# A change to a kernel

A Trainium2 kernel in raw Bass. Each change is traced through the code before it is run; then its result is given, and at the end why.

## The inputs

From the reference program:

~~~python
D_MODEL = 1024
BATCH = 1
SEQ = 256
DEPTH = 2
DEC_BATCH = 8
DEC_SEQ = 8
PAST_LEN = 1024
PAGE_SIZE = 128
N_MIXERS = 2
N_SWA_LAYERS = (DEPTH + 1) // 2
N_GLA_LAYERS = DEPTH // 2
SWA_HEAD_DIM = 64
SWA_HEADS = D_MODEL // SWA_HEAD_DIM
SWA_KV_HEADS = SWA_HEADS // 4
SWA_GROUP = SWA_HEADS // SWA_KV_HEADS
WINDOW = 128
SWA_BLOCK = 128
ROPE_THETA = 10000.0
GLA_HEADS = 4
GLA_KEY_DIM = D_MODEL // 2
GLA_VAL_DIM = D_MODEL
GLA_DK = GLA_KEY_DIM // GLA_HEADS
GLA_DV = GLA_VAL_DIM // GLA_HEADS
GLA_GATE_RANK = 16
GLA_GATE_NORMALIZER = 16.0
GLA_CHUNK = 64
N_EXPERTS = 64
TOP_K = 8
N_GROUPS = 8
TOPK_GROUPS = 4
EXPERT_FF = D_MODEL // 4
SHARED_FF = EXPERT_FF
ROUTED_SCALE = 2.5
MOE_BLOCK = 128
NORM_EPS = 1e-6
kernel_name = "hybrid_swa_gla_moe_adaln_step"
_drawn_inputs = setup_inputs
def setup_inputs(seed: int = 0) -> dict:
    key = jax.random.key(seed)
    ks = iter(jax.random.split(key, 40))
    f32 = jnp.float32
    def nrm(shape, scale):
        return jax.random.normal(next(ks), shape, f32) * scale
    D = D_MODEL
    qkv_w = (SWA_HEADS + 2 * SWA_KV_HEADS) * SWA_HEAD_DIM
    gla_in = 2 * GLA_KEY_DIM + 2 * GLA_VAL_DIM
    return {
        "x_prompt": nrm((BATCH, SEQ, D), 1.0),
        "x_sample": nrm((DEC_BATCH, DEC_SEQ, D), 1.0),
        "c_prompt": nrm((BATCH, D), 1.0),
        "c_sample": nrm((DEC_BATCH, D), 1.0),
        "cache_swa_k": nrm((N_SWA_LAYERS, DEC_BATCH, WINDOW, SWA_KV_HEADS, SWA_HEAD_DIM), 1.0),
        "cache_swa_v": nrm((N_SWA_LAYERS, DEC_BATCH, WINDOW, SWA_KV_HEADS, SWA_HEAD_DIM), 1.0),
        "state_gla": nrm((N_GLA_LAYERS, DEC_BATCH, GLA_HEADS, GLA_DK, GLA_DV), 0.5),
        "norm_mix_g": 1.0 + nrm((DEPTH, D), 0.05),
        "norm_ffn_g": 1.0 + nrm((DEPTH, D), 0.05),
        "final_g": 1.0 + nrm((D,), 0.05),
        "ada_w": nrm((DEPTH, D, 6 * D), 0.5 * D ** -0.5),
        "ada_b": nrm((DEPTH, 6 * D), 0.02),
        "swa_wqkv": nrm((N_SWA_LAYERS, D, qkv_w), D ** -0.5),
        "swa_sinks": nrm((N_SWA_LAYERS, SWA_HEADS), 0.5),
        "swa_wo": nrm((N_SWA_LAYERS, SWA_HEADS * SWA_HEAD_DIM, D), (SWA_HEADS * SWA_HEAD_DIM) ** -0.5),
        "gla_win": nrm((N_GLA_LAYERS, D, gla_in), D ** -0.5),
        "gla_wa1": nrm((N_GLA_LAYERS, D, GLA_GATE_RANK), D ** -0.5),
        "gla_wa2": nrm((N_GLA_LAYERS, GLA_GATE_RANK, GLA_KEY_DIM), GLA_GATE_RANK ** -0.5),
        "gla_ba": nrm((N_GLA_LAYERS, GLA_KEY_DIM), 0.1),
        "gla_norm_g": 1.0 + nrm((N_GLA_LAYERS, GLA_DV), 0.05),
        "gla_wo": nrm((N_GLA_LAYERS, GLA_VAL_DIM, D), GLA_VAL_DIM ** -0.5),
        "moe_router": nrm((DEPTH, D, N_EXPERTS), D ** -0.5),
        "moe_bias": nrm((DEPTH, N_EXPERTS), 0.01),
        "moe_wg": nrm((DEPTH, N_EXPERTS, D, EXPERT_FF), D ** -0.5),
        "moe_wu": nrm((DEPTH, N_EXPERTS, D, EXPERT_FF), D ** -0.5),
        "moe_wd": nrm((DEPTH, N_EXPERTS, EXPERT_FF, D), EXPERT_FF ** -0.5),
        "shared_wg": nrm((DEPTH, D, SHARED_FF), D ** -0.5),
        "shared_wu": nrm((DEPTH, D, SHARED_FF), D ** -0.5),
        "shared_wd": nrm((DEPTH, SHARED_FF, D), SHARED_FF ** -0.5),
    }
def setup_inputs(seed=0):
    import zlib
    import numpy as np
    out = dict(_drawn_inputs(seed))
    spreads = {}
    factors = {'swa_sinks': 7.515}
    for name, (base, spread) in spreads.items():
        noise = np.random.default_rng([zlib.crc32(name.encode()), seed]).standard_normal(out[name].shape)
        drawn = base * np.exp(spread * noise) if base else spread * noise
        out[name] = __import__('jax').numpy.asarray(drawn.astype(out[name].dtype))
    for name, factor in factors.items():
        out[name] = (out[name] * factor).astype(out[name].dtype)
    return out
~~~

## The kernel

This version passes the check below. Parts that the changes do not touch are left out, as marked.

~~~python
from contextlib import ExitStack
import concourse.bass as bass
import numpy as np
from concourse import mybir
F32 = mybir.dt.float32
F32R = mybir.dt.float32r
BF16 = mybir.dt.bfloat16
I32 = mybir.dt.int32
ALU = mybir.AluOpType
ACT = mybir.ActivationFunctionType
AX = mybir.AxisListType
P = 128
D = 1024
KC = D // P
SEQ = 256
DB, DT = 8, 8
NS = DB * DT
# ... lines 18 to 22 left out
G = HEADS // KVH
GH, DK, DV = 4, 128, 256
NE, FF = 64, 256
NGRP = 8
NGU, NDN = 5, 5
# ... lines 28 to 30 left out
GUW, DNW = 4096, 2048
# ... lines 32 to 53 left out
PASSES = pass_plan()
NP = len(PASSES)
# ... lines 56 to 166 left out
class Flag:
# ... lines 168 to 173 left out
    def wait(self, eng, n=None):
        n = self.n if n is None else n
        if n > 0:
            eng.wait_ge(self.h, n)
def decoder_step(nc, a, debug=None):
    with ExitStack() as ctx:
        names = {}
        def sb(name, shape, dt=F32, c=ctx):
            names[name] = names.get(name, -1) + 1
            return c.enter_context(nc.sbuf_tensor(f"s_{name}_{names[name]}", shape, dt))
        def sem(name):
            return ctx.enter_context(nc.semaphore(name))
        def flag(name):
            return Flag(sem(name))
        pair = [ctx.enter_context(nc.psum_tensor(f"banks{i}", [P, 2, 512], F32)) for i in range(2)]
        bank = [pair[i // 2][:, i % 2, :] for i in range(4)]
        ybank = ctx.enter_context(nc.psum_tensor("ybank", [P, 2, 512], F32))
        bank += [ybank[:, 0, :], ybank[:, 1, :]]
# ... lines 192 to 270 left out
        def root(act, i, b):
            act.wait_ge(N["sum_psum"], 2 * i + 2)
            act.copy(part_of[i], b[:, 0:T]).then_inc(N["part_full"], 1)
# ... lines 274 to 294 left out
        def chunk_normed(eng, i, k):
            eng.wait_ge(N["h_full"], KC * i + k + 1)
        def normed(eng, i):
            eng.wait_ge(N["h_full"], KC * (i + 1))
            eng.wait_ge(N["hs_full"], i + 1)
# ... lines 300 to 365 left out
        def ada_copy(act, n):
            act.wait_ge(item_used.h, ada_used[n])
            act.copy(asb[n % 2][:, :], ada_bank(n)[:, :]).then_inc(A["copied"], 1)
# ... lines 369 to 386 left out
        def front():
# ... lines 388 to 391 left out
            with ExitStack() as c:
# ... lines 393 to 469 left out
                def _(pe):
# ... lines 471 to 536 left out
                    def scores(u):
                        kind, x, ch = units_[u]
                        nh, nk = shape(u)
                        bk = pair[u % 2]
# ... lines 541 to 608 left out
                def _(act):
# ... lines 610 to 621 left out
                    def token_out(g):
# ... lines 623 to 629 left out
                        for x in range(2 if g == 3 else 1):
# ... lines 631 to 637 left out
                            last = act.copy(o, i_)
# ... lines 639 to 642 left out
                    def turned_out(f):
# ... lines 644 to 647 left out
                        if part_ < 2 and t == 2:
                            last = act.copy(qs[:, :, part_, :, :].rearrange("p b g t -> p g b t"),
                                            b.rearrange("p (g x) -> p g x", x=P)[:, :, 0:NS].rearrange("p g (b t) -> p g b t", t=DT))
                        elif part_ < 2:
                            last = act.copy(qT[:, 4 * part_:4 * part_ + 4, t0:t0 + tn], b.rearrange("p (j t) -> p j t", t=P)[:, :, 0:tn])
                        else:
                            last = act.copy(kT[:, :, t0:t0 + tn], b.rearrange("p (j t) -> p j t", t=P)[:, 0:2, 0:tn])
# ... lines 655 to 667 left out
                    for i in range(U + 3):
# ... lines 669 to 678 left out
                        if 2 <= i < U + 2:
# ... lines 680 to 685 left out
                            if nh == 2:
                                j = nk // P
                                last = act.copy(pT[u % 2].rearrange("p (h j) t -> p h j t", h=2)[:, :, 0:j, :],
                                                b.rearrange("p (h j t) -> p h j t", h=2, t=P)[:, :, 0:j, :])
                            else:
                                act.copy(pT[u % 2][:, 0, :], b[:, 0:P])
                                last = act.copy(pT[u % 2][0:NS, 1, :], b[0:NS, P:2 * P])
# ... lines 693 to 696 left out
                def _(dve):
# ... lines 698 to 738 left out
                    for i in range(U + 3):
                        if i == 2:
                            rope(2)
                        if i < U:
                            kind, x, ch = units_[i]
                            nh, nk = shape(i)
                            bk, s, q = pair[i % 2], sc[i % 3], st[:, i % 3, :, :]
# ... lines 746 to 769 left out
                            dve.wait_ge(F["o_psum"], u + 1)
                            if kind == "prompt":
                                last = dve.tensor_copy(oT[:, ch, P * x:P * x + P], b[:, 0:P])
                            else:
                                last = dve.tensor_copy(oT[:, :, SEQ + DT * x:SEQ + DT * x + DT], b[:, 0:64].rearrange("p (c t) -> p c t", t=DT))
                            last.then_inc(F["o_out"], 1)
                        if i - 1 in AT_SLOT:
                            ada_mod(dve, AT_SLOT[i - 1])
                out_projection(1, wo_slots, oT, mod[0][:, 16:24, :], mod[0][:, 32:40, :], mod[0][:, 24:32, :], lambda dve: None)
                for eng in (block.scalar, block.vector, block.gpsimd):
                    eng(lambda e: stored.wait(e))
        def gla():
# ... lines 782 to 788 stand in the diff
                s0_in = [sem(f"gla_state_in{h}") for h in range(GH)]
                qk = sb("qk", [P, 8, T], c=c)
                work = sb("work", [P, 3, D], c=c)
                flat = work[:, :, :].rearrange("p t d -> p (t d)")
                vt = work
                ke = [flat[:, 512 * i:512 * i + 512].rearrange("p (c i j) -> p c i j", c=2, j=64) for i in range(2)]
                qe = flat[:, 1024:2048].rearrange("p (h t) -> p h t", h=GH)
                koff = flat[:, 2048:2560].rearrange("p (h n j) -> p h n j", h=GH, n=2)
                qoff = flat[:, 2560:3072].rearrange("p (h n j) -> p h n j", h=GH, n=2)
                s0b = [sb(f"s0{i}", [P, DB, DV], c=c) for i in range(2)] + [hbuf[:, 0:DB * DV].rearrange("p (b e) -> p b e", b=DB)]
                s0 = [s0b[0], s0b[1], s0b[2], s0b[0]]
                kd = sb("kd", [P, GH, 2, P], c=c)
# ... lines 801 to 811 left out
                eb = qi = g_
# ... lines 813 to 822 left out
                def _(pool):
                    pool.wait_ge(S["acc_out"], 2)
# ... lines 825 to 862 left out
                def _(pe):
# ... lines 864 to 873 left out
                    for n in range(8):
# ... lines 875 to 877 left out
                        if n >= 3:
                            pe.wait_ge(G["qk_full"], n - 2)
# ... lines 880 to 884 left out
                        else:
                            last.then_inc(G["qk_psum"], 1)
                def used_by(n):
                    return (item_used.h, item_used.n - (1 if n < 4 else 0)) if n % 4 == 3 else (G["qk_psum"], n - n // 4 + 1)
# ... lines 889 to 891 left out
                def _(pe):
                    pe.wait_ge(G["qk_full"], 7)
                    r_groups = token_major(pe, (4, 5), ("r_psum", "r_full"))
                    for g in range(5):
# ... lines 896 to 898 left out
                        for u in (2 * g, 2 * g + 1):
                            h, n = order_u[u]
                            pe.wait_ge(G["ke_full"], u + 1)
# ... lines 902 to 913 left out
                    for h in range(GH):
                        pe.matmul(bank[6][0:NS, NS * h:NS * h + NS], ks[:, h, :], qi[:, h, SEQ:T], start=True, stop=True)
# ... lines 916 to 918 left out
                    pe.wait_ge(G["r_full"], 5)
# ... lines 920 to 950 left out
                    def prompt(u):
# ... lines 952 to 959 left out
                        if n:
                            pe.matmul(o[:, 0:DV], qi[:, h, P:2 * P], sp_[:, h, :], start=False, stop=True)
# ... lines 962 to 981 left out
                def _(act):
                    act.wait_ge(G["a1_psum"], 1)
                    act.copy(a1T[:, :], bank[7][:, 0:T]).then_inc(G["a1_full"], 1)
# ... lines 985 to 991 left out
                    def qk_out(n):
                        act.wait_ge(*qk_seen[n])
                        act.activation(qk[:, n, :], qk_bank[n % 3][:, 0:T], ACT.Copy, scale=DK ** -0.5 if n < 4 else 1.0).then_inc(G["qk_full"], 1)
                    def ke_exps(u):
# ... lines 996 to 1005 left out
                        last.then_inc(G["ke_exp"], 1)
# ... lines 1007 to 1009 left out
                    act.activation(eb[:, :, :], b_[:, :, :], ACT.Exp)
                    act.activation(ks[:, :, :], b_[:, :, SEQ:T], ACT.Exp, scale=-1.0)
                    act.wait_ge(G["diff_full"], 1)
                    for x in (qe, kd[:, :, :, :], koff, qoff):
                        act.activation(x, x, ACT.Exp)
                    act.activation(kds[:, :, :], kds[:, :, :], ACT.Exp).then_inc(G["decay_full"], 1)
# ... lines 1016 to 1019 left out
                    for g in range(4):
                        for u in (2 * g, 2 * g + 1):
                            act.wait_ge(G["at_psum"], u + 1)
                            act.copy(kdt[:, u, :], bank[4 + u % 2][:, 0:P]).then_inc(G["kdt_full"], 1)
                            if u + 2 < 8:
                                ke_exps(u + 2)
                    act.wait_ge(G["r_full"], 5)
# ... lines 1027 to 1052 left out
                    for k in range(KC):
                        act.wait_ge(G["oT_psum"], k + 1)
                        act.activation(qk[:, k, :], bank[k % 2][:, 0:T], ACT.Copy, scale=vt2[:, V2_GN + k % 2:V2_GN + k % 2 + 1]).then_inc(G["oT_full"], 1)
                @block.vector
                def _(dve):
# ... lines 1058 to 1076 left out
                    dve.tensor_tensor(kds[:, :, :].rearrange("p h (b t) -> p h b t", t=DT), bs[:, :, :, DT - 1:DT].to_broadcast([P, GH, DB, DT]), bs,
                                      ALU.subtract)
                    dve.wait_ge(G["scan_step"], 3)
                    dve.tensor_tensor(qe.rearrange("p h (x j) -> p h x j", j=16), b_[:, :, 0:SEQ].rearrange("p h (x j) -> p h x j", j=16),
                                      refs[:, :, :, :].rearrange("p h n x -> p h (n x)").unsqueeze(3).to_broadcast([P, GH, 16, 16]),
                                      ALU.subtract).then_inc(G["diff_full"], 1)
                    dve.wait_ge(G["decay_full"], 1)
                    dve.tensor_copy(ebl[:, :, 0], eb[:, :, SEQ - 1])
                    dve.tensor_copy(ebl[:, :, 1:9], eb[:, :, SEQ:T].rearrange("p h (b t) -> p h b t", t=DT)[:, :, :, DT - 1]).then_inc(G["scan_step"], 1)
                    dve.wait_ge(G["scan_step"], 4)
                    dve.wait_ge(G["qk_full"], 4)
                    q2 = qk[:, 0:4, 0:SEQ].rearrange("p h (n t) -> p h n t", n=2)
# ... lines 1089 to 1095 stand in the diff
                        kk = qk[:, 4 + h, P * n:P * n + P].rearrange("p (c j) -> p c j", c=2).unsqueeze(2).to_broadcast([P, 2, 4, 64])
                        dve.tensor_tensor(ke[u % 2], ke[u % 2], kk, ALU.mult).then_inc(G["ke_full"], 1)
                    dve.wait_ge(G["qk_full"], 8)
                    dve.tensor_tensor(kd[:, :, :, :], kd[:, :, :, :], k2, ALU.mult)
                    dve.tensor_tensor(koff, koff, k2[:, :, :, 0:64], ALU.mult)
                    ke_mult(0)
                    ke_mult(1)
                    dve.tensor_tensor(kds[:, :, :], kds[:, :, :], qk[:, 4:8, SEQ:T], ALU.mult)
                    dve.tensor_tensor(ks[:, :, :], ks[:, :, :], qk[:, 4:8, SEQ:T], ALU.mult)
                    def token_out(dst, g, seen, full):
                        b = bank[g % 2]
                        dve.wait_ge(*seen)
# ... lines 1108 to 1114 left out
                    for g in range(5):
                        token_out(rs, g, (G["r_psum"], g + 1) if g < 4 else (item_used.h, gates["r"]), "r_full")
# ... lines 1117 to 1128 left out
                    def keys_by_row(i):
# ... lines 1130 to 1135 left out
                        dve.tensor_copy(qz[i % 2][:, :, :].rearrange("p c (d x) -> p c d x", x=40)[:, :, :, 0:8],
                                        qi[:, h, SEQ:T].rearrange("p (c d t) -> p c d t", c=2, d=4)).then_inc(G["km_full"], 1)
# ... lines 1138 to 1193 left out
                    for h in (1, 2, 3):
                        store_state(h, h)
                    pool.wait_ge(G["s0_out"], 64)
                out_projection(3, gwo_slots, qk, mod[1][:, 16:24, :], mod[1][:, 32:40, :], mod[1][:, 24:32, :],
                               lambda dve: dve.wait_ge(G["s0_out"], 64))
                for eng in (block.scalar, block.vector):
                    @eng
                    def _(e):
                        e.wait_ge(G["s0_out"], 64)
                        stored.wait(e)
        LOAD_ORDER = [r for experts in PASSES for r, _ in experts]
        pass_of = {r: p for p, experts in enumerate(PASSES) for r, _ in experts}
# ... lines 1206 to 1212 stand in the diff
        dn_count, last_dn = [0], [None] * NDN
        gu_of, dn_of = {}, {}
        def expert_slots(l):
            for r in LOAD_ORDER:
                s = units[0] % NGU
                units[0] += 1
                d = dn_count[0] % NDN
                dn_count[0] += 1
                slot_in[s].n += 32
                down_in[d].n += 16
                gu_of[(l, r)] = (s, slot_in[s].n, last_item[s])
                dn_of[(l, r)] = (d, down_in[d].n, last_dn[d])
                last_item[s] = (S["gu_full"], l * NP + pass_of[r] + 1)
                last_dn[d] = (S["y_full"], 2 * (l * NP + pass_of[r] + 1))
        def expert_stream(l, dn_ring):
            wg, wu, wd = a["moe_wg"][l], a["moe_wu"][l], a["moe_wd"][l]
            @block.sync
            def _(sp):
                sp.wait_ge(S["order_full"], l + 1)
                for r in LOAD_ORDER:
# ... lines 1233 to 1241 left out
                    sp.dma_start(dn_ring[:, d, :], wd[e].rearrange("(p f) n -> p (f n)", p=P)).then_inc(down_in[d].h, 16)
# ... lines 1243 to 1252 left out
        def moe(l):
            with ExitStack() as c:
                dn_ring = sb("dn_ring", [P, NDN, DNW], c=c)
                expert_slots(l)
                expert_stream(l, dn_ring)
# ... lines 1258 to 1260 left out
                wovS = sb("wovS", [P, 3, NE], c=c)
                wpartS = sb("wpartS", [P, 3, NE, 4], F32R, c=c)
                ovh = sb("ovh", [P, 2, T], c=c)
# ... lines 1264 to 1268 left out
                with ExitStack() as c1:
                    tok32 = [sb(f"tok32_{t}", [P, D], c=c1) for t in range(2)] + [hbuf[:, KC * T:KC * T + D]]
                    slc, mm = (sb(n, [P, 3, NE], c=c1) for n in ("slc", "mm"))
                    mb2 = sb("mb2", [P, 3, 2, NE], BF16, c=c1)
                    t8 = sb("t8", [P, 24, 8], c=c1)
                    gs, gm, m8 = (sb(n, [P, 3, 8], c=c1) for n in ("gs", "gm", "m8"))
                    gr = sb("gr", [P, 3, 8], c=c1)
                    sm = sb("sm", [P, 3, 2], c=c1)
                    sigT = sb("sigT", [P, 2, P], c=c1)
                    pw = sb("pw", [P, 3, 2, NE], c=c1)
                    pwT = sb("pwT", [P, 3, P], c=c1)
                    keyr, over, perm = (sb(n, [P, NE], c=c1) for n in ("keyr", "over", "perm"))
                    cols = sb("cols", [P, 8], c=c1)
                    ones_b = upper_b[:, 2, :]
                    @block.gpsimd
# ... lines 1284 to 1289 stand in the diff
                                pool.wait_ge(S["tok_lo"], 3 * l + 2)
                            hi = htok[:, t, 0, :] if t < 2 else htok2[0:NS, :]
                            lo = htok[:, t, 1, :] if t < 2 else htok2[NS:P, :]
                            pool.tensor_tensor(lo, tok32[t][0:tn, :], hi.bitcast(F32), ALU.subtract).then_inc(S["tok_lo"], 1)
                    logit, logit2, R1 = bank[6], bank[4][0:NE, 0:NS], bank[6][:, 256:320]
                    @block.tensor
                    def _(pe):
                        aux_in.wait(pe)
                        for k in range(KC):
                            chunk_normed(pe, 2 * l + 1, k)
                            for t in range(2):
                                last = pe.matmul(logit[64 * t:64 * t + 64, 0:P], router[:, k, :], hT[:, k, P * t:P * t + P],
                                                 start=(k == 0), stop=(k == KC - 1))
                        last.then_inc(S["r_psum"], 1)
# ... lines 1304 to 1306 left out
                        last.then_inc(S["r_psum"], 1)
# ... lines 1308 to 1321 left out
                        pe.transpose(W2[:, 64:128], sigT[0:64, 1, :], ident[0:64, 0:64]).then_inc(S["r_psum"], 1)
# ... lines 1323 to 1367 left out
                    def _(act):
                        act.wait_ge(S["r_psum"], 3 * l + 1)
                        act.activation(sigT[:, 0, :], logit[:, 0:P], ACT.Sigmoid).then_inc(S["r_sig"], 1)
                        act.wait_ge(S["r_psum"], 3 * l + 2)
                        act.activation(sigT[0:NE, 1, :].rearrange("p (u t) -> p u t", u=2), logit2.unsqueeze(1).to_broadcast([NE, 2, NS]),
                                       ACT.Sigmoid).then_inc(S["r_sig"], 1)
                        for n, (t, k4) in enumerate((t, k4) for t in range(3) for k4 in range(2)):
# ... lines 1375 to 1379 left out
                            act.copy(tok32[t][0:tn, :].rearrange("p (m a) -> p m a", m=8)[:, :, 64 * k4:64 * k4 + 64], src)
                            act.copy(hi.rearrange("p (m a) -> p m a", m=8)[:, :, 64 * k4:64 * k4 + 64], src).then_inc(S["tok_hi"], 1)
                        act.wait_ge(S["sh_psum"], 2 * l + 1)
                        act.activation(ovh[:, 0, :], bank[2][:, 0:T], ACT.Silu).then_inc(S["sh_silu"], 1)
                        act.wait_ge(S["pw_psum"], l + 1)
                        act.copy(pwT[:, :, :], W1[:, 0:384].rearrange("p (t n) -> p t n", n=P)).then_inc(S["pwT_full"], 1)
                        act.wait_ge(S["sh_psum"], 2 * l + 2)
                        act.activation(ovh[:, 1, :], bank[4][:, 0:T], ACT.Silu).then_inc(S["sh_silu"], 1)
                    @block.vector
                    def _(dve):
                        dve.wait_ge(S["r_psum"], 3 * l + 3)
# ... lines 1391 to 1431 left out
                        dve.tensor_copy(order[0:1, :], W0[0:1, 384:448]).then_inc(S["order_full"], 1)
                        dve.wait_ge(S["order_full"], l + 1)
# ... lines 1434 to 1442 left out
                        dve.tensor_tensor(ovh[:, 0, :], ovh[:, 0, :], bank[3][:, 0:T], ALU.mult).then_inc(S["sh_h"], 1)
# ... lines 1444 to 1451 left out
                        dve.tensor_tensor(wpartS[0:NS, 2, :, 1], w_[0:NS, 2, :], wpartS[0:NS, 2, :, 0].bitcast(F32), ALU.subtract)
                        step(dve.tensor_tensor(wovS[:, :, :], posS[:, :, :], cc("caprow").unsqueeze(1).to_broadcast([P, 3, NE]), ALU.subtract))
                        step(dve.tensor_scalar(wovS[:, :, :], wovS[:, :, :], -BIG, None, ALU.is_ge))
                        step(dve.tensor_tensor(wovS[:, :, :], wovS[:, :, :], w_, ALU.mult))
                        dve.wait_ge(S["sh_silu"], 2 * l + 2)
                        dve.tensor_tensor(ovh[:, 1, :], ovh[:, 1, :], bank[5][:, 0:T], ALU.mult).then_inc(S["sh_h"], 1)
                c2 = ExitStack()
                sel = sb("sel", [P, 3, 4 * P], F32R, c=c2)
                gt = sb("gt", [P, 448], F32R, c=c2)
                yhi, ylo = (sb(n, [P, 2, 512], F32R, c=c2) for n in ("yhi", "ylo"))
                sg, hh = (sb(n, [P, FF], c=c2) for n in ("sg", "hh"))
                hTs = sb("hTs", [P, 2, P], c=c2)
# ... lines 1464 to 1470 stand in the diff
                    if q == 0:
                        return xg[:, j, k, :]
                    if q % 2:
                        return xg[:, (k // 2 + 2 * (q == 1)) % 4, 4 * (k % 2) + j, :]
                    return xg[:, j, 4 * (k % 2) + k // 2, :]
                def fill_target(q, f):
                    n = BATCHES[q]
                    if q == 0:
                        return xg[:, 0:n, 2 * f:2 * f + 2, :]
                    if q % 2:
                        return xg[:, (f // 2 + 2 * (q == 1)) % 4, 4 * (f % 2):4 * (f % 2) + n, :]
# ... lines 1482 to 1498 left out
                def hT_at(p):
                    return l * (NP + 2 * NB) + 2 + p + 2 * sum(last_of(x) for x in range(p))
                shown = [(htok[:, 0, 0, :], 0), (htok[:, 0, 1, :], 0), (htok[:, 1, 0, :], 1), (htok[:, 1, 1, :], 1), (htok2[:, :], 2)]
                @block.tensor
                def _(pe):
# ... lines 1504 to 1520 left out
                    def combine(p):
                        pe.wait_ge(S["y_low"], 2 * (l * NP + p + 1))
                        pe.wait_ge(S["gt_full"], l * NP + p + 1)
                        g = gt
                        for y in (yhi, ylo):
                            for t in range(2):
                                for half in range(2):
                                    pe.matmul(acc[(t, half)], g[:, t * P:(t + 1) * P], y[:, half, :], start=False,
                                              stop=(p == NP - 1 and y is ylo))
                            for half in range(2):
                                last = pe.matmul(bank[6][:, :], g[:, 320 - 64 * half:448 - 64 * half], y[:, half, :], start=False,
                                                 stop=(p == NP - 1 and y is ylo and half == 1))
                        return last
                    slot_in[sd_].wait(pe, sd_n)
                    pe.wait_ge(S["sh_h"], 2 * (l + 1))
                    for t, (t0, tn) in enumerate(TILES):
                        for half in range(2):
                            for f in range(2):
                                last = pe.matmul(acc[(t, half)], ovh[:, f, t0:t0 + tn], shd[:, f, 512 * half:512 * half + 512],
                                                 start=(f == 0), stop=False)
                    item_used.up(pe.drain())
                    pe.wait_ge(S["tok_lo"], 3 * (l + 1))
                    for f in range(4):
                        pe.wait_ge(S["sel_full"], l * NB + 1)
                        if f >= 2:
                            pe.wait_ge(S[("fill_act", "fill_dve")[f % 2]], l * NFILL // 2 + 1)
# ... lines 1547 to 1552 stand in the diff
                            f = 3 if q == 0 else 7
                            pe.wait_ge(S["fill_act"], filled(q, f - 1) // 2 + 1)
                            pe.wait_ge(S["fill_dve"], filled(q, f) // 2)
                        pe.wait_ge(S["hT_full"], hT_at(p))
                        for r in ranks:
                            s, n, _ = gu_of[(l, r)]
                            pe.wait_ge(slot_in[s].h, n)
                        for k in range(KC):
                            for r, o, n in groups:
                                w = gu_ring[:, gu_of[(l, r)][0], :].rearrange("p (u k n) -> p k u n", u=2, n=FF)
                                last = pe.matmul(W0[o:o + n, :], tokens_of(p, k)[:, o:o + n], w[:, k, :, :],
                                                 start=(k == 0), stop=(k == KC - 1))
                        last.then_inc(S["gu_full"], 1)
                        fills = fills_in(p)
                        if fills:
                            if p:
                                pe.wait_ge(S["y_low"], 2 * (l * NP + p))
# ... lines 1570 to 1574 left out
                        pe.wait_ge(S["hh_full"], l * NP + p + 1)
# ... lines 1576 to 1582 left out
                        pe.wait_ge(S["hT_full"], hT_at(p) + 1)
                        if fills:
                            pe.wait_ge(S["fill_act"], (filled(q + 1, fills[-2]) + 1) // 2)
                            pe.wait_ge(S["fill_dve"], (filled(q + 1, fills[-1]) + 1) // 2)
                        for r in ranks:
                            d, n, _ = dn_of[(l, r)]
                            pe.wait_ge(down_in[d].h, n)
                        for half in range(2):
                            for f in range(2):
                                for r, o, n in groups:
                                    w0 = D * f + 512 * half
                                    last = pe.matmul((W1, W2)[half][o:o + n, :], hTs[:, f, o:o + n],
# ... lines 1595 to 1601 stand in the diff
                    def fill_out(q, f):
                        act.wait_ge(S["fill_full"], filled(q, f))
                        act.copy(fill_target(q, f), fill_source(q, f)).then_inc(S["fill_act"], 1)
                    def weights_out(q):
                        n = BATCHES[q]
                        return act.copy(wall[:, 0:n, :, :].rearrange("p j e u -> p (j e u)"), W0[:, 256:256 + 16 * n])
                    def slot_out(p):
                        names, j = [r for r, _ in PASSES[p]], BATCH_OF[p][1]
                        for r, o, n in column_groups(PASSES[p]):
                            w = wall[o:o + n, j, names.index(r), :]
                            act.activation(wsl[p % 2][o:o + n, 0:1], w[:, 0:1], ACT.Identity, bias=w[:, 1:2])
                            last = act.copy(wsl[p % 2][o:o + n, 1:2], w[:, 2:3])
                        return last
                    act.wait_ge(S["h_kept"], 16 * (l + 1))
                    fill_out(0, 0)
                    fill_out(0, 2)
                    act.wait_ge(S["tr_full"], l * (NP + 1) + 1)
                    weights_out(0).then_inc(S["hT_full"], 1)
# ... lines 1620 to 1625 stand in the diff
                        for f in fills_in(p)[::2]:
                            fill_out(q + 1, f)
                        if p + 1 < NP and not last_of(p):
                            if p:
                                act.wait_ge(S["gt_full"], l * NP + p)
                            slot_out(p + 1)
                        act.wait_ge(S["tr_full"], l * (NP + 1) + p + 2)
                        act.copy(hTs[:, :, :], W0[:, 0:FF].rearrange("p (f s) -> p f s", s=P)).then_inc(S["hT_full"], 1)
                        if last_of(p):
                            weights_out(q + 1).then_inc(S["hT_full"], 1)
                            act.wait_ge(S["hT_full"], hT_at(p) + 2)
                            act.wait_ge(S["gt_full"], l * NP + p)
                            slot_out(p + 1).then_inc(S["hT_full"], 1)
                        for half in range(2):
# ... lines 1640 to 1646 stand in the diff
                        for h in range(BATCHES[q]):
                            experts = PASSES[BATCH_START[q] + h]
                            caps = [cap for _, cap in experts]
                            if len(set(caps)) == 1:
                                n, cap, r0 = len(experts), caps[0], experts[0][0]
                                last = dve.tensor_tensor(sel[:, :, h * P:(h + 1) * P].rearrange("p t (e s) -> p t e s", s=cap),
                                                         cc("slot")[:, 0:cap].unsqueeze(1).unsqueeze(1).to_broadcast([P, 3, n, cap]),
                                                         posS[:, :, r0:r0 + n].unsqueeze(3).to_broadcast([P, 3, n, cap]), ALU.is_equal)
                            else:
                                for r, cap, o in places(experts):
                                    last = dve.tensor_tensor(sel[:, :, h * P + o:h * P + o + cap],
                                                             cc("slot")[:, 0:cap].unsqueeze(1).to_broadcast([P, 3, cap]),
                                                             posS[:, :, r:r + 1].to_broadcast([P, 3, cap]), ALU.is_equal)
                        last.then_inc(S["sel_full"], 1)
                    def fill_out(q, f):
                        dve.wait_ge(S["fill_full"], filled(q, f))
                        dve.tensor_copy(fill_target(q, f), fill_source(q, f)).then_inc(S["fill_dve"], 1)
                    dve.wait_ge(S["tok_lo"], 3 * (l + 1))
                    select(0)
                    dve.wait_ge(S["h_kept"], 16 * (l + 1))
                    fill_out(0, 1)
                    fill_out(0, 3)
# ... lines 1669 to 1674 stand in the diff
                        dve.scalar_tensor_tensor(hh[:, :], sg[:, :], wsl[p % 2][:, 0:1], W0[:, FF:2 * FF], ALU.mult, ALU.mult).then_inc(S["hh_full"], 1)
                        for f in fills_in(p)[1::2]:
                            fill_out(q + 1, f)
                        for half in range(2):
                            dve.wait_ge(S["y_high"], 2 * (l * NP + p) + half + 1)
                            dve.tensor_tensor(ylo[:, half, :], (W1, W2)[half], yhi[:, half, :].bitcast(F32), ALU.subtract).then_inc(S["y_low"], 1)
                            if half == 0:
# ... lines 1682 to 1699 stand in the diff
                    ada_gap(2)
                    next_norm(c, l, i, acct, gate, mod[1][:, 8:16, :], mod[1][:, 0:8, :])
# ... lines 1702 to 1707 stand in the diff
                last = pe.transpose(b[:, t0:t0 + tn], acct[0:tn, t, m * P:(m + 1) * P], ident[0:tn, 0:tn])
            last.then_inc(S["back_psum"], 1)
        def next_norm(c, l, i, acct, gate, scale, shift):
            sq_of[i] = sb("sq", [P, 4, T], c=c)
            part_of[i] = sb("part", [P, T], c=c)[:, :]
            asb[:] = [sb(f"asb{x}", [P, 512], c=c) for x in range(2)]
            turn = (W0, W1, W2)
            @block.tensor
            def _(pe):
                pe.wait_ge(S["acc_out"], 2 * (l + 1))
                for m in range(KC):
                    back(pe, l, i, acct, turn[m % 3], m, 3)
# ... lines 1720 to 1735 left out
            def _(dve):
                for m in range(KC):
                    dve.wait_ge(S["back_psum"], KC * l + m + 1)
# ... lines 1739 to 1742 left out
        def final(c, l, i, acct, gate):
            E = {n: sem("final_" + n) for n in ("x_psum", "scaled", "sample_full", "y_full", "out")}
# ... lines 1745 to 1751 left out
            out = [ybank, pair[1], pair[0]]
# ... lines 1753 to 1755 left out
            def _(pe):
# ... lines 1757 to 1761 left out
                pe.wait_ge(S["acc_out"], 2 * (l + 1))
                for m in range(KC):
                    back(pe, l, i, acct, turn[m % 2], m, 2)
# ... lines 1765 to 1785 left out
            def _(dve):
                dve.memset(stt[:, :, :], 1.0).then_inc(E["y_full"], 1)
                for m in range(KC):
                    dve.wait_ge(S["back_psum"], KC * l + m + 1)
# ... lines 1790 to 1796 left out
                dve.scalar_tensor_tensor(yt[:, 0, :], flat_out(0), stt[:, 2, 0:1], g_row, ALU.mult, ALU.mult).then_inc(E["y_full"], 1)
                dve.wait_ge(E["scaled"], 2)
                dve.tensor_tensor(yt[:, 1, :], yt[:, 1, :], g_row, ALU.mult).then_inc(E["y_full"], 1)
# ... lines 1800 to 1807 left out
            def _(sp):
                for t in range(2):
                    sp.wait_ge(E["y_full"], 2 + t)
                    sp.dma_start(a["y_prompt"][0, P * t:P * t + P, :], yt[:, t, :]).then_inc(E["out"], 16)
                sp.wait_ge(E["out"], 32)
            @block.gpsimd
            def _(pool):
                stored.wait(pool)
        def rest(l, dn_ring, wovS, dg, ovh):
            w_in, rows, dg_in, up_in, silu_in, h_in, sums_in = (sem(f"rest_{n}{l}") for n in ("w", "rows", "dg", "up", "silu", "h", "sums"))
            wg, wu, wd = a["moe_wg"][l], a["moe_wu"][l], a["moe_wd"][l]
            gw = dn_ring[:, 0:2, :].rearrange("p s n -> p (s n)").rearrange("p (k n) -> p k n", n=512)
# ... lines 1820 to 1830 stand in the diff
                        for w, o in ((wg, 0), (wu, FF)):
                            act.dma_start(gw[:, :, o:o + FF], w[e].rearrange("(k p) n -> p k n", p=P)).then_inc(w_in, 16)
                        act.dma_start(dw, wd[e].rearrange("(f p) n -> p f n", p=P)).then_inc(w_in, 16)
                        for f in range(2):
# ... lines 1835 to 1842 stand in the diff
                        last.then_inc(dg_in, 1)
                        dve.wait_ge(rows, it + 1)
                        for f in range(2):
                            dve.wait_ge(silu_in, it * 2 + (f + 1))
                            dve.tensor_tensor(ovh[:, f, :], ovh[:, f, :], W2[:, 0:T], ALU.mult).then_inc(h_in, 1)
# ... lines 1848 to 1855 stand in the diff
                        for t, (t0, tn) in enumerate(TILES):
                            last = pe.matmul(W0[:, t0:t0 + tn], ones[0:tn, :], dg[0:tn, t0:t0 + tn], start=True, stop=True)
                        last.then_inc(rows, 1)
                        pe.wait_ge(w_in, it * 48 + 48)
                        for f in range(2):
                            if f:
                                pe.wait_ge(h_in, it * 4 + 2)
                            for u, b in ((0, W1), (1, W2)):
                                for k in range(KC):
                                    last = pe.matmul(b[:, 0:T], gw[:, k, FF * u + P * f:FF * u + P * f + P], hT[:, k, :],
                                                     start=(k == 0), stop=(k == KC - 1))
                            last.then_inc(up_in, 1)
                        pe.wait_ge(h_in, it * 4 + 4)
                        for t, (t0, tn) in enumerate(TILES):
                            for half in range(2):
                                for f in range(2):
# ... lines 1872 to 1878 stand in the diff
            units[0] += 1
            stream(slot, parts)
            return slot, slot_in[slot].n
        def ada_next(n, slot, used):
            l, r = ROUNDS[n]
            stream(slot, weights(a["ada_w"][l, r]), used)
            ada_slots.append(slot)
            ada_in.append(slot_in[slot].n)
        def ada_gap(i):
            for n in ada_pair(i):
                slot = units[0] % NGU
                units[0] += 1
# ... lines 1891 to 1942 left out
~~~

## The check

Each version is built for the chip and then run in the instruction-level simulator with its race detector on. The run must end, and the outputs must be finite and agree with the reference within bounds. A version can fail by a data race, a semaphore race, a deadlock, NaN or inf, wrong values, a read of memory that it has not written, or a refusal by the build. The simulator fills memory that was never written with NaN and refuses most reads of bytes that still belong to an earlier tile.

## Change 1, to the kernel above

~~~diff
--- before.py
+++ after.py
@@ -782,7 +782,7 @@
             with ExitStack() as c:
                 G = {n: sem("gla_" + n) for n in (
                     "zeroed", "a1_psum", "a1_full", "gate_psum", "gate_full", "neg_full", "exp_full", "ln_full", "scan_step", "b_full",
-                    "diff_full", "qk_psum", "qk_full", "decay_full", "qprod_full", "ke_exp", "ke_full", "r_psum", "r_full",
+                    "diff_full", "qk_psum", "qk_full", "decay_full", "ke_exp", "ke_full", "r_psum", "r_full",
                     "at_psum", "at_full", "kdt_full", "samp_psum", "samp_full", "v_psum", "v_full", "silu_full", "o_psum", "sq_full", "o_full",
                     "sp_full", "km_full", "so_psum", "so_out", "st_psum", "st_full", "s0_out", "sum_full", "rstd_full",
                     "scaled", "oT_psum", "oT_full")}
@@ -1089,7 +1089,7 @@
                     k2 = qk[:, 4:8, 0:SEQ].rearrange("p h (n t) -> p h n t", n=2)
                     dve.tensor_tensor(qe, qe, qk[:, 0:4, 0:SEQ], ALU.mult)
                     dve.tensor_tensor(qoff, qoff, q2[:, :, :, 64:P], ALU.mult)
-                    dve.tensor_tensor(qi[:, :, :], eb[:, :, :], qk[:, 0:4, :], ALU.mult).then_inc(G["qprod_full"], 1)
+                    dve.tensor_tensor(qi[:, :, :], eb[:, :, :], qk[:, 0:4, :], ALU.mult)
                     def ke_mult(u):
                         h, n = order_u[u]
                         dve.wait_ge(G["ke_exp"], u + 1)
@@ -1206,7 +1206,7 @@
         SEMS = ("r_psum", "r_sig", "tok_psum", "tok_hi", "tok_lo", "sh_psum", "sh_silu", "sh_h", "topk_full",
                 "cnt_psum", "pw_full", "pw_psum", "pwT_full", "perm_full", "sort_psum", "order_full", "h_kept",
                 "sel_full", "fill_full", "fill_act", "fill_dve", "gu_full", "silu_full", "hh_full", "tr_full", "hT_full",
-                "gt_full", "y_full", "y_high", "y_low", "acc_full", "acc_out", "back_psum")
+                "gt_full", "y_full", "y_high", "y_low", "acc_full", "acc_out", "acc_out2", "back_psum")
         S = {n: sem(n) for n in SEMS}
         order = sb("order", [P, NE], I32)
         excess = sb("excess", [P, 2], I32)
@@ -1284,6 +1284,7 @@
                     def _(pool):
                         normed(pool, 2 * l + 1)
                         pool.dma_start(h_saved, hbuf[:, 0:KC * T]).then_inc(S["h_kept"], 16)
+                        pool.wait_ge(S["order_full"], l + 1)
                         for t, (t0, tn) in enumerate(TILES):
                             pool.wait_ge(S["tok_hi"], 6 * l + 2 * t + 2)
                             if t == 2:
@@ -1464,7 +1465,7 @@
                 wsl = [sb(f"wsl{i}", [P, 2], c=c2) for i in range(2)]
                 wall = sb("wall", [P, 4, 4, 4], c=c2)
                 dg = hbuf[:, 3 * D:3 * D + T]
-                rest_pe, rest_act, rest_dve = rest(l, dn_ring, wovS, dg, ovh)
+                any_left, rest_pe, rest_act, rest_dve = rest(l, dn_ring, wovS, dg, ovh)
                 xg = hbuf[:, :].rearrange("p (b u s) -> p b u s", b=4, s=P)
                 def tokens_of(p, k):
                     q, j = BATCH_OF[p]
@@ -1547,6 +1548,8 @@
                         fill(0, f)
                     slot_weights(0).then_inc(S["tr_full"], 1)
                     for p in range(NP):
+                        if p == NP - 1:
+                            left = any_left(pe)
                         groups, (q, j) = column_groups(PASSES[p]), BATCH_OF[p]
                         ranks = [r for r, _ in PASSES[p]]
                         if j == 0:
@@ -1595,7 +1598,7 @@
                                                      dn_ring[:, dn_of[(l, r)][0], w0:w0 + 512], start=(f == 0), stop=(f == 1))
                             last.then_inc(S["y_full"], 1)
                     pe.wait_ge(S["y_low"], 2 * (l + 1) * NP)
-                    rest_pe(pe)
+                    rest_pe(pe, left)
                     combine(NP - 1).then_inc(S["acc_full"], 1)
                 @block.scalar
                 def _(act):
@@ -1620,6 +1623,8 @@
                     act.wait_ge(S["hT_full"], hT_at(0) - 1)
                     slot_out(0).then_inc(S["hT_full"], 1)
                     for p in range(NP):
+                        if p == NP - 1:
+                            left = any_left(act)
                         q = BATCH_OF[p][0]
                         act.wait_ge(S["gu_full"], l * NP + p + 1)
                         act.activation(sg[:, :], W0[:, 0:FF], ACT.Silu).then_inc(S["silu_full"], 1)
@@ -1640,7 +1645,7 @@
                             act.wait_ge(S["y_full"], 2 * (l * NP + p) + half + 1)
                             act.copy(yhi[:, half, :], (W1, W2)[half]).then_inc(S["y_high"], 1)
                     act.wait_ge(S["y_low"], 2 * (l + 1) * NP)
-                    rest_act(act)
+                    rest_act(act, left)
                 @block.vector
                 def _(dve):
                     def select(q):
@@ -1669,6 +1674,8 @@
                     dve.wait_ge(S["tr_full"], l * (NP + 1) + 1)
                     select(1)
                     for p in range(NP):
+                        if p == NP - 1:
+                            left = any_left(dve)
                         q = BATCH_OF[p][0]
                         dve.wait_ge(S["silu_full"], l * NP + p + 1)
                         dve.wait_ge(S["hT_full"], hT_at(p))
@@ -1682,18 +1689,20 @@
                                 dve.tensor_scalar(gt[:, :], cc("token"), wsl[p % 2][:, 1:2], None, ALU.is_equal).then_inc(S["gt_full"], 1)
                         if last_of(p) and q + 2 < NB:
                             select(q + 2)
-                    rest_dve(dve)
+                    rest_dve(dve, left)
                 acct = hbuf[:, 0:3 * D].rearrange("p (t d) -> p t d", d=D)
                 @block.scalar
                 def _(act):
                     act.wait_ge(S["acc_full"], l + 1)
-                    act.copy(acct[:, 0, :], ybank[:, :, :].rearrange("p a b -> p (a b)"))
                     act.copy(acct[0:NS, 2, 0:512], bank[6][0:NS, :])
-                    act.copy(acct[0:NS, 2, 512:1024], bank[6][NS:P, :]).then_inc(S["acc_out"], 1)
+                    act.copy(acct[0:NS, 2, 512:1024], bank[6][NS:P, :])
+                    act.copy(acct[:, 0, 0:512], ybank[:, 0, :]).then_inc(S["acc_out"], 1)
+                    act.copy(acct[:, 0, 512:1024], ybank[:, 1, :]).then_inc(S["acc_out2"], 1)
                 @block.vector
                 def _(dve):
                     dve.wait_ge(S["acc_full"], l + 1)
-                    dve.tensor_copy(acct[:, 1, :], pair[1][:, :, :].rearrange("p a b -> p (a b)")).then_inc(S["acc_out"], 1)
+                    dve.tensor_copy(acct[:, 1, 0:512], pair[1][:, 0, :]).then_inc(S["acc_out"], 1)
+                    dve.tensor_copy(acct[:, 1, 512:1024], pair[1][:, 1, :]).then_inc(S["acc_out2"], 1)
                 c2.close()
                 gate, i = mod[l][:, 40:48, :], 2 * (l + 1)
                 if l == 0:
@@ -1702,6 +1711,8 @@
                 else:
                     final(c, l, i, acct, gate)
         def back(pe, l, i, acct, b, m, lag):
+            if m == KC // 2:
+                pe.wait_ge(S["acc_out2"], 2 * (l + 1))
             if m >= lag:
                 pe.wait_ge(N["x_full"], KC * (i - 1) + m - lag + 1)
             for t, (t0, tn) in enumerate(TILES):
@@ -1820,11 +1831,11 @@
             dw = dn_ring[:, 2, :].rearrange("p (f n) -> p f n", f=2)
             h_back = sem(f"rest_hT{l}")
             def any_left(eng):
-                eng.wait_ge(S["gt_full"], (l + 1) * NP)
+                eng.wait_ge(S["gt_full"], l * NP + 1)
                 return eng.value_load(excess[0:1, 0:1], min_val=0, max_val=T) > 0
-            def rest_act(act):
+            def rest_act(act, left):
                 act.wait_ge(S["y_full"], 2 * (l + 1) * NP)
-                with act.If(any_left(act)):
+                with act.If(left):
                     act.dma_start(hbuf[:, 0:KC * T], h_saved).then_inc(h_back, 16)
                     with act.Fori(0, NE) as it:
                         e = act.value_load(order[0:1, bass.ds(it, 1)], min_val=0, max_val=NE - 1)
@@ -1835,8 +1846,8 @@
                             act.wait_ge(up_in, it * 2 + (f + 1))
                             act.activation(ovh[:, f, :], W1[:, 0:T], ACT.Silu).then_inc(silu_in, 1)
                         act.wait_ge(sums_in, it + 1)
-            def rest_dve(dve):
-                with dve.If(any_left(dve)):
+            def rest_dve(dve, left):
+                with dve.If(left):
                     with dve.Fori(0, NE) as it:
                         for t, (t0, tn) in enumerate(TILES):
                             last = dve.tensor_scalar(dg[0:tn, t0:t0 + tn], ident[0:tn, 0:tn], wovS[0:tn, t, bass.ds(it, 1)], None, ALU.mult)
@@ -1848,8 +1859,8 @@
                             dve.wait_ge(h_in, it * 4 + (2 * f + 1))
                             dve.tensor_tensor(ovh[:, f, :], ovh[:, f, :], W0[:, 0:T], ALU.mult).then_inc(h_in, 1)
                         dve.wait_ge(sums_in, it + 1)
-            def rest_pe(pe):
-                with pe.If(any_left(pe)):
+            def rest_pe(pe, left):
+                with pe.If(left):
                     pe.wait_ge(h_back, 16)
                     with pe.Fori(0, NE) as it:
                         pe.wait_ge(dg_in, it + 1)
@@ -1872,7 +1883,7 @@
                                     last = pe.matmul(acc[(t, half)], ovh[:, f, t0:t0 + tn], dw[:, f, 512 * half:512 * half + 512],
                                                      start=False, stop=False)
                         last.then_inc(sums_in, 1)
-            return rest_pe, rest_act, rest_dve
+            return any_left, rest_pe, rest_act, rest_dve
         qkv_slots, qkv_in, win_slots, win_in = [], [], {}, {}
         def stream_next(parts):
             slot = units[0] % NGU
~~~

### Trace

1. The hunks in order.
 - GLA semaphore list: `qprod_full` removed.
 - GLA vector: the `qi` product loses its increment.
 - `SEMS`: `acc_out2` added.
 - MoE pool: `pool.wait_ge(S["order_full"], l + 1)` ahead of the three low-part subtractions (tok32, htok, htok2).
 - `rest(...)` now also returns `any_left`.
 - PE, ACT and DVE load `left` at the top of pass NP-1 and hand it to `rest_*`.
 - Accumulator copies: bank 6 first, then ybank split by bank; DVE splits pair[1] by bank. First halves raise `acc_out`, second halves `acc_out2`.
 - `back`: a wait on `acc_out2` at m = 4.
 - `any_left`: the threshold falls from `(l + 1) * NP` to `l * NP + 1`.

2. Does a reader of `qi` lose its order when `qprod_full` goes? No printed line waits on it. A waiter in omitted lines would fail at the lookup, and no printed line shows one. PE reads `qi[:, h, SEQ:T]` after its loop of `pe.wait_ge(G["ke_full"], u + 1)`, so ke_full is 8 by then. The `qi` product precedes `ke_mult(0)` on the vector queue, which the Trainium skill's PSUM page describes as strict FIFO. The skill's VectorE page says the next operation does not start until the pipe empties, while warning that this does not make a same-engine read safe. PE is another engine waiting on a completion increment of a later vector instruction, so it is covered.

3. The warning matters for DVE's own read of `qi` in `keys_by_row`. Between product and read stand `ke_mult` calls, the kd, koff, kds and ks products, and waits such as `(item_used.h, gates["r"])`. The product's own increment ordered that read only if something waited on it, and no printed line does. The start of `keys_by_row` is omitted, so its exact wait is unseen. The removed increment held nothing in the printed lines.

4. Can the pool wait close a cycle? For l = 0 it needs order_full = 1; for l = 1, 2. The increment is DVE's `tensor_copy(order[0:1, :], ...)`, once a layer. The printed waiters on tok_lo are PE before the fills (`3 * (l + 1)`), DVE before `select(0)`, and the pool itself at t = 2 (`3 * l + 2`, met by its own t = 0 and 1). Both cross-engine waits come after the order copy in program order. ACT's printed waits in the routing block are r_psum, sh_psum and pw_psum, with no tok_lo. PE lines 1323 to 1367 are omitted; the printed lines show no path from tok_lo to order_full.

5. Pool now reads tok32 later. Who reuses those bytes? After `c1` closes, sel, gt, yhi, wall and others may lie there. DVE's `select(0)` follows its tok_lo wait. ACT's `weights_out(0)` follows tr_full, which PE raises after its own tok_lo wait; yhi, sg, hh, gt and hTs come later still. `tok32[2]` is hbuf 2560:3584. Fills write hbuf only after `fill_full`, and PE produces fills after `pe.wait_ge(S["tok_lo"], 3 * (l + 1))`. That closes the reuse.

6. Is `excess` written before gt_full = l*NP+1? The printed vector, scalar and PE code of the pass phase does not write it. It must be written in the routing phase, whose vector lines are partly omitted. The first gt increment is DVE's at p = 0, half 0, behind all vector work of that phase. For l = 1 the threshold is NP+1, reachable only by layer 1's first pass, so layer 0's value cannot be picked up. Layer 0's loads precede that layer's last combine, hence precede layer 1's write.

7. Can the early load hang? At the top of p = NP-1, PE has issued pass 0's y matmuls. ACT has copied yhi for p = 0, and DVE has issued the p = 0 gt compare. For all three the needed increment depends only on issued work. gt_full has one incrementer, so the wait has one meaning.

8. Which orders did the old threshold carry?
 - PE: `pe.wait_ge(S["y_low"], 2 * (l + 1) * NP)` precedes `rest_pe`, and the last y_low follows the last gt write on DVE.
 - ACT: the same y_low wait stands before `rest_act`.
 - DVE: `rest_dve` writes dg, hbuf 3072:3392, from ident and wovS. PE's reads of xg for the last pass ended before gu_full, from which silu_full, hh_full and y_high follow. DVE has waited for y_high.
 - The combine still has `pe.wait_ge(S["gt_full"], l * NP + p + 1)`.
 All are covered.

9. Is `left` stale by the time of `If`? It comes from `value_load(...) > 0`, the form used before. Between load and `If` on PE, ACT and DVE only straight instructions stand; the next value_load on ACT is inside the rest loop. Each engine has its own `left`, assigned because NP-1 is always reached.

10. Accumulator copies, with indices. bank 4 and 5 are ybank, 2 and 3 are pair[1]. ACT's order: bank 6 rows 0:64, bank 6 rows 64:128, bank 4 (acc_out), bank 5 (acc_out2). DVE: bank 2 (acc_out), bank 3 (acc_out2). Shapes are [P,512] to [P,512], fp32, PSUM to SBUF. acc_out reaches 2(l+1) exactly when columns 0:512 of all three token tiles and both sample halves are done, given FIFO on each engine. acc_out2 likewise totals 2 per layer.

11. `back` at m = 0..3 reads columns m*128 up to 511. At m = 4 it starts at 512, after `pe.wait_ge(S["acc_out2"], 2 * (l + 1))`; m = 7 ends at 1023. Both callers walk m from 0, so none skips m = 4.

12. Could PE write a bank that a second-half copy still reads? Those copies read banks 3 and 5. In `next_norm` the targets are W0, W1, W2, which hold pass results while acc occupies ybank, pair[1] and bank 6, so they are other banks. In `final`, `turn` is omitted; bank 6 would also be safe, since its copies now precede acc_out. Output transposes go to ybank, pair[1] and pair[0]; lines 1765 to 1785 are omitted. Anything after m = 4 is past the acc_out2 wait.

13. The other waiter: GLA's `pool.wait_ge(S["acc_out"], 2)`. It is now released while banks 3 and 5 may still be being copied. GpSimd cannot touch PSUM, and the only SBUF bytes in question are acct columns 512:1024. Pool writes there would already have clashed with `back`'s reads after the same wait. Both acc_out increments follow acc_full, so the ring and c2 tiles are finished. This neighbour is unharmed.

14. Later hbuf writes by the norm need chunks that pass through `back_psum` for all m, hence after acc_out2. The semaphore total is unchanged: one removed, one added.

15. Weighing: no printed fault. The riskiest new access is PE's transpose of acct while second-half copies run, closed by `if m == KC // 2: pe.wait_ge(S["acc_out2"], 2 * (l + 1))`. What remains are omitted lines: a leftover `qprod_full` waiter, an interleaved PE write to bank 3 or 5 in the norm, or a tok_lo wait before the sort. The forecast is a pass.

Verdict before the run: it passes the check (chance of passing: 86 in 100).

### Result

The version passed the check.

## Why change 1 passed

A near version failed with a data race:

~~~text
PsumBankConflict: PSUM bank conflict (core 0): PE WRITE(bank6) and the earlier Activation READ(bank6) both use PSUM bank 6, partitions 64-95, and nothing orders them: the earlier instruction is Activation instruction #995 and engine PE is only synchronized with Activation instructions through #993.
Prior Instruction I-12820 : ACT TensorCopy out=[dt.float32@s_hbuf_0_set+2560:[[4096, 64], [1, 512]]] in=[dt.float32@bank6_set+32768:[[512, 64], [1, 512]]]  update:S[acc_out2]++1
[cut]
~~~

From that version to this one:

~~~diff
--- before.py
+++ after.py
@@ -1695,8 +1695,8 @@
                 def _(act):
                     act.wait_ge(S["acc_full"], l + 1)
-                    act.copy(acct[:, 0, 0:512], ybank[:, 0, :])
-                    act.copy(acct[0:NS, 2, 0:512], bank[6][0:NS, :]).then_inc(S["acc_out"], 1)
-                    act.copy(acct[:, 0, 512:1024], ybank[:, 1, :])
-                    act.copy(acct[0:NS, 2, 512:1024], bank[6][NS:P, :]).then_inc(S["acc_out2"], 1)
+                    act.copy(acct[0:NS, 2, 0:512], bank[6][0:NS, :])
+                    act.copy(acct[0:NS, 2, 512:1024], bank[6][NS:P, :])
+                    act.copy(acct[:, 0, 0:512], ybank[:, 0, :]).then_inc(S["acc_out"], 1)
+                    act.copy(acct[:, 0, 512:1024], ybank[:, 1, :]).then_inc(S["acc_out2"], 1)
                 @block.vector
                 def _(dve):
~~~

The change splits the accumulator copies so that PE may begin `back` earlier. The weak place is PSUM bank 6, which PE writes again early in the phase after `acc_out`. This version copies both halves of bank 6 first. It raises `acc_out` only on the later `act.copy(acct[:, 0, 0:512], ybank[:, 0, :]).then_inc(S["acc_out"], 1)`. By the PSUM page, ScalarE's queue is strict FIFO, so the wait `pe.wait_ge(S["acc_out"], 2 * (l + 1))` covers both bank 6 reads. The copies that may still run read banks 5 and 3.

In the near version, `act.copy(acct[0:NS, 2, 512:1024], bank[6][NS:P, :])` came last and raised `acc_out2`. The message names it as #995, a read of bank 6 on partitions 64 up, writing at offset 2560 (2 × 1024 + 512). PE was synchronized with Activation only through #993, which by position is the copy that raised `acc_out`. The `acc_out2` wait stands only at `m == KC // 2`, that is m = 4, so a PE write before it was unordered. The message does not say whether the PE write is in `next_norm` or `final`, and the printed lines of neither show it.

Deciding rule, from the message and the PSUM page: two engines' accesses to one bank and quadrant must be ordered.

On a chip. No chip run of this version is shown, and a pass in the simulator leaves that open.

The trace in hindsight. The forecast was right. Step 12 decided it: bank 6 is safe "since its copies now precede acc_out", which is the reordering that separates the two versions. Step 15 instead ranked the `acct` transposes as riskiest; the `acc_out2` wait at m = 4 does close those.

Step 10 is false in "Shapes are [P,512] to [P,512]": the two bank 6 copies are [64,512], since NS = 8 × 8 = 64.

Steps 2, 3, 4, 6, 12, 13 and 14 rested partly on left-out lines. The pass settles, for the simulator, the doubts over a leftover `qprod_full` waiter, a `tok_lo` cycle and an interleaved write to bank 3 or 5. Whether `rest` ran past its `If` is not shown, so step 8's orders inside it stay open.

To carry over. When one completion semaphore over PSUM evacuation is split in two, list every bank the other engine writes between the first wait and the second and check that all reads of those banks, in every quadrant written, are issued no later than the copy that raises the first semaphore.
